# A change to a kernel

A Trainium2 kernel in Tile. Each change is traced through the code before it is run; then its result is given, and at the end why.

## The inputs

From the reference program:

~~~python
D_MODEL = 1024
BATCH = 1
SEQ = 512
DEPTH = 1
GRID_W = 64
CTX_LEN = 256
D_MIX = 2 * D_MODEL
SSD_WIDTH = D_MIX // 2
SSD_HEAD_DIM = 64
SSD_HEADS = SSD_WIDTH // SSD_HEAD_DIM
SSD_GROUPS = 2
SSD_HPG = SSD_HEADS // SSD_GROUPS
SSD_STATE = 128
SSD_CONV_CH = SSD_WIDTH + 2 * SSD_GROUPS * SSD_STATE
GDN_WIDTH = D_MIX - SSD_WIDTH
GDN_HEAD_DIM = 128
GDN_HEADS = GDN_WIDTH // GDN_HEAD_DIM
GDN_CONV_CH = 3 * GDN_WIDTH
N_DIR = 2
CONV_K = 5
CHUNK = 64
D_IN_PROJ = SSD_WIDTH + SSD_CONV_CH + N_DIR * SSD_HEADS + GDN_CONV_CH + GDN_WIDTH + 2 * N_DIR * GDN_HEADS
D_FF = ((8 * D_MODEL // 3 + 255) // 256) * 256
DEEPNORM_ALPHA = (2.0 * DEPTH) ** 0.25
DEEPNORM_BETA = (8.0 * DEPTH) ** -0.25
DT_MIN = 1e-3
DT_MAX = 1e-1
LN_EPS = 1e-5
RMS_EPS = 1e-6
kernel_name = "hymba_ssd_gdn_deepnorm_prefix_dit"
f32 = jnp.float32
_drawn_inputs = setup_inputs
def setup_inputs(seed: int = 0) -> dict:
    key = jax.random.key(seed)
    ks = iter(jax.random.split(key, 32))
    def nrm(shape, scale):
        return jax.random.normal(next(ks), shape, f32) * scale
    def dt_bias(shape):
        u = jax.random.uniform(next(ks), shape, f32)
        dt = jnp.exp(u * (math.log(DT_MAX) - math.log(DT_MIN)) + math.log(DT_MIN))
        return dt + jnp.log(-jnp.expm1(-dt))
    def a_log(shape):
        return jnp.log(jax.random.uniform(next(ks), shape, f32, 1.0, 16.0))
    L = DEPTH
    return {
        "x": nrm((BATCH, SEQ, D_MODEL), 1.0),
        "c": nrm((BATCH, D_MODEL), 1.0),
        "ctx": nrm((BATCH, CTX_LEN, D_MODEL), 1.0),
        "c_ctx": nrm((D_MODEL,), 1.0),
        "w_ada": nrm((L, D_MODEL, 6 * D_MODEL), D_MODEL ** -0.5),
        "b_ada": nrm((L, 6 * D_MODEL), 0.02),
        "w_in": nrm((L, D_MODEL, D_IN_PROJ), D_MODEL ** -0.5),
        "conv_w_ssd": nrm((L, CONV_K, SSD_CONV_CH), CONV_K ** -0.5),
        "conv_b_ssd": nrm((L, SSD_CONV_CH), 0.02),
        "dt_bias_ssd": dt_bias((L, N_DIR, SSD_HEADS)),
        "a_log_ssd": a_log((L, N_DIR, SSD_HEADS)),
        "d_skip_ssd": 1.0 + nrm((L, SSD_HEADS), 0.1),
        "norm_w_ssd": 1.0 + nrm((L, SSD_WIDTH), 0.1),
        "conv_w_gdn": nrm((L, CONV_K, GDN_CONV_CH), CONV_K ** -0.5),
        "dt_bias_gdn": dt_bias((L, N_DIR, GDN_HEADS)),
        "a_log_gdn": a_log((L, N_DIR, GDN_HEADS)),
        "norm_w_gdn": 1.0 + nrm((L, GDN_HEAD_DIM), 0.1),
        "w_out": nrm((L, D_MIX, D_MODEL), D_MIX ** -0.5 * DEEPNORM_BETA),
        "ln1_g": 1.0 + nrm((L, D_MODEL), 0.1),
        "ln1_b": nrm((L, D_MODEL), 0.02),
        "w_ffn_gate": nrm((L, D_MODEL, D_FF), D_MODEL ** -0.5),
        "w_ffn_up": nrm((L, D_MODEL, D_FF), D_MODEL ** -0.5),
        "w_ffn_down": nrm((L, D_FF, D_MODEL), D_FF ** -0.5 * DEEPNORM_BETA),
        "ln2_g": 1.0 + nrm((L, D_MODEL), 0.1),
        "ln2_b": nrm((L, D_MODEL), 0.02),
    }
def setup_inputs(seed=0):
    import zlib
    import numpy as np
    out = dict(_drawn_inputs(seed))
    spreads = {}
    factors = {'ctx': 3.531,
     'c_ctx': 2.747,
     'b_ada': 2.777,
     'conv_b_ssd': 8.0,
     'd_skip_ssd': 7.254,
     'norm_w_ssd': 2.721,
     'a_log_gdn': 12.173,
     'norm_w_gdn': 3.036,
     'ln1_b': 2.758,
     'ln2_b': 2.858}
    for name, (base, spread) in spreads.items():
        noise = np.random.default_rng([zlib.crc32(name.encode()), seed]).standard_normal(out[name].shape)
        drawn = base * np.exp(spread * noise) if base else spread * noise
        out[name] = __import__('jax').numpy.asarray(drawn.astype(out[name].dtype))
    for name, factor in factors.items():
        out[name] = (out[name] * factor).astype(out[name].dtype)
    return out
~~~

## The kernel

This version passes the check below. Parts that the changes do not touch are left out, as marked.

~~~python
import math
from contextlib import ExitStack
from itertools import chain
import concourse.bass as bass
import concourse.tile as tile
from concourse import mybir
from concourse._compat import with_exitstack
F32 = mybir.dt.float32
F32R = mybir.dt.float32r
AF = mybir.ActivationFunctionType
ALU = mybir.AluOpType
AX = mybir.AxisListType
D = 1024
SEQ = 512
CTX = 256
TOK = SEQ + CTX
KD = D // 128
DFF = 2816
KF = DFF // 128
BIG = 3.0e38
ALPHA = 2.0 ** 0.25
# ... lines 22 to 27 left out
STEPS = [(P_, 4), (P_, 5), (Q_, 5), (Q_, 4), (P_, 0), (P_, 1), (P_, 2), (P_, 3), (Q_, 3), (Q_, 2), (Q_, 1), (Q_, 0)]
# ... lines 29 to 34 left out
):
    nc = tc.nc
    V, S, G, T = nc.vector, nc.scalar, nc.gpsimd, nc.tensor
# ... lines 38 to 41 left out
    wp = ctx.enter_context(tc.tile_pool(name="wp", bufs=2))
    dram = ctx.enter_context(tc.tile_pool(name="dram", bufs=1, space=bass.MemoryType.DRAM))
    mmps = ctx.enter_context(ExitStack())
    psm = mmps.enter_context(tc.tile_pool(name="psm", bufs=3, space=bass.MemoryType.PSUM))
    psa = mmps.enter_context(tc.tile_pool(name="psa", bufs=1, space=bass.MemoryType.PSUM))
    pst_ = mmps.enter_context(tc.tile_pool(name="pst_", bufs=1, space=bass.MemoryType.PSUM))
    psc = mmps.enter_context(tc.tile_pool(name="psc", bufs=1, space=bass.MemoryType.PSUM))
    def pa(shape, name):
        return psa.tile(shape, F32, tag="pa", name=name)
    def ptp(shape, name):
        return pst_.tile(shape, F32, tag="tp", name=name)
    def pch(shape, name, tag):
        return psc.tile(shape, F32, tag=tag, name=name)
    ident = const.tile([128, 128], F32, name="ident")
    G.memset(ident, 0.0)
    G.affine_select(out=ident, in_=ident, compare_op=ALU.not_equal, fill=1.0, base=0,
                    pattern=[[-1, 128]], channel_multiplier=1)
# ... lines 59 to 61 left out
        G.affine_select(out=t, in_=t, compare_op=ALU.is_ge, fill=fill, base=0,
                        pattern=[[1 if upper else -1, n]], channel_multiplier=-1 if upper else 1)
# ... lines 64 to 70 left out
    V.tensor_copy(out=grd64[0:64, 0, :], in_=grd_f[0:64, 0:64])
    V.tensor_copy(out=grd64[64:128, 0, :], in_=grd_b[64:128, 64:128])
    V.tensor_copy(out=grd64[0:64, 1, :], in_=grd_b[0:64, 0:64])
    V.tensor_copy(out=grd64[64:128, 1, :], in_=grd_f[64:128, 64:128])
    V.tensor_copy(out=grdA[0:64, :], in_=grd_f[0:64, 0:64])
    V.tensor_copy(out=grdA[64:128, :], in_=grd_f[64:128, 64:128])
    below = const.tile([128, 128], mybir.dt.uint8, name="below")
    V.tensor_scalar(out=below, in0=grd_f, scalar1=0.0, scalar2=None, op0=ALU.is_lt)
    mhalf = const.tile([128, 64], F32, name="mhalf")
    G.memset(mhalf, -0.5)
    mixer = ctx.enter_context(ExitStack())
# ... lines 82 to 92 left out
    nw_gdn = vecs[:, 248:249]
    ln1c = vecs[:, 256:272].rearrange("p (a m) -> p a m", a=2)
    with tc.tile_pool(name="setup", bufs=1) as sp:
# ... lines 96 to 120 left out
        V.tensor_copy(out=vecs[:, 0:249], in_=pv[:, 0:249])
        V.tensor_copy(out=vecs[:, 256:272], in_=pv[:, 256:272])
        xT = sp.tile([128, KD, TOK], F32, name="xT")
        for k in range(KD):
            pt = psm.tile([128, 512], F32, tag="mm", name="pt")
            pt2 = psm.tile([128, 256], F32, tag="mm", name="pt2")
# ... lines 127 to 133 left out
        S.activation(out=s16, in_=c16, func=AF.Silu)
        pc = pa([128, 16], "pc")
        T.transpose(pc, s16, ident[0:16, 0:16])
        V.tensor_copy(out=sil, in_=pc)
        silc = const.tile([128, 8], F32, name="silc")
        V.tensor_copy(out=silc, in_=sil[:, 0:8])
# ... lines 140 to 151 left out
        V.tensor_tensor(out=mod.rearrange("p (g m) i -> p g m i", g=4),
                        in0=pmod.rearrange("p m (g r) -> p g m r", g=4)[:, :, :, 0:2],
                        in1=bada[:, 0:16].rearrange("p (g m) -> p g m", g=4).unsqueeze(3).to_broadcast([128, 4, 4, 2]),
                        op=ALU.add)
        V.tensor_scalar(out=mod[:, 8:16, :], in0=mod[:, 8:16, :], scalar1=1.0, scalar2=None, op0=ALU.add)
# ... lines 157 to 165 left out
    def load(src, kt=KD, n=128):
        w = wp.tile([128, kt, n], F32, tag="raw", bufs=3, name="raw")
        nc.sync.dma_start(out=w, in_=src)
        return w
    def split(raw, lo_eng):
        kt = raw.shape[1]
        n = raw.shape[2]
        hi = wp.tile([128, kt, n], F32R, tag="hi", bufs=2, name="hi")
        lo = wp.tile([128, kt, n], F32R, tag="lo", bufs=2, name="lo")
        S.copy(out=hi, in_=raw)
        lo_eng.tensor_tensor(out=lo, in0=raw, in1=hi.bitcast(F32), op=ALU.subtract)
        return hi, lo
    def mm3(ps, hi, lo, a_hi, a_lo, kt, first=True, last=True):
# ... lines 179 to 186 left out
    def proj(raw, with_ctx, lo_eng=G):
        hi, lo = split(raw, lo_eng)
        pl = psm.tile([128, SEQ], F32, tag="mm", name="pl")
        mm3(pl, hi, lo, *h_lat, KD)
        pcx = None
        if with_ctx:
            pcx = psm.tile([128, CTX], F32, tag="mm", name="pcx")
# ... lines 194 to 201 stand in the diff
        s = src[:, 0:SEQ].rearrange("p (c t) -> p c t", t=64)
        op(d[:, 0:8:2, :], s[:, 0:4, :])
# ... lines 204 to 228 left out
        S.activation(out=out, in_=in_, func=AF.Silu)
# ... lines 230 to 241 left out
    def spill_tok(srcT, nt, dst_d):
        dst = cv.tile([128, 6, 128], F32, tag="dst", name="dst")
        to_tok(srcT, nt, lambda t0, n, p: S.copy(out=dst[:, t0:t0 + n, :], in_=p))
        nc.scalar.dma_start(out=dst_d, in_=dst[:, 0:nt, :])
    def ssd_proj(g):
        pl, pcx = proj(load(win(XBC0 + 1024 + 128 * g, 128)), True)
        m = 8 + g
        bT = cv.tile([128, TOK], F32, tag="chT", name="bT")
        silu(bT, conv(pl, pcx, cw_ssd[:, :, m], cb_ssd[:, m:m + 1]))
        nc.scalar.dma_start(out=bT_d[g], in_=bT)
        spill_tok(bT, 6, bt_d[g])
        yield
        pl, pcx = proj(load(win(XBC0 + 1280 + 128 * g, 128)), False)
        m = 10 + g
        cT = cv.tile([128, TOK], F32, tag="chT", name="cT")[:, 0:SEQ]
        silu(cT, conv(pl, None, cw_ssd[:, :, m], cb_ssd[:, m:m + 1])[:, 0:SEQ])
        nc.scalar.dma_start(out=cT_d[g], in_=cT)
        yield
        for i in range(4):
            m = 4 * g + i
            pl, pcx = proj(load(win(XBC0 + 128 * m, 128)), True)
            xsT = cv.tile([128, TOK], F32, tag="chT", name="xsT")
            silu(xsT, conv(pl, pcx, cw_ssd[:, :, m], cb_ssd[:, m:m + 1]))
            spill_tok(xsT, 6, xt_d[g, :, :, i * 128:(i + 1) * 128])
            yield
    def z_proj(g):
        for i in range(4):
            pl, _ = proj(load(win(Z0 + 512 * g + 128 * i, 128)), False)
            zT = cv.tile([128, TOK], F32, tag="chT", name="zT")[:, 0:SEQ]
            silu(zT, pl)
            spill_tok(zT, 4, zt_d[g, :, :, i * 128:(i + 1) * 128])
            yield
    def ssd_load(g, pool):
        r = {"xtok": pool.tile([128, 6, 512], F32, name="xtok"), "bT": pool.tile([128, TOK], F32, name="bT"),
             "cT": pool.tile([128, SEQ], F32, name="cT"), "btok": pool.tile([128, 6, 128], F32, name="btok")}
        for nm, src in (("btok", bt_d), ("xtok", xt_d), ("bT", bT_d), ("cT", cT_d)):
            nc.sync.dma_start(out=r[nm], in_=src[g])
        return r
    def b3(ap, n):
        return ap.unsqueeze(2).to_broadcast([ap.shape[0], ap.shape[1], n])
    def ssd_states(g, r):
        xtok, btok, bT, cT = r["xtok"], r["btok"], r["bT"], r["cT"]
# ... lines 284 to 290 stand in the diff
        cbd = sd.tile([128, 4], F32, tag="cbd", name="cbd")
        cf = sd.tile([128, 4, 8], F32, tag="cf", name="cf")
        for t in range(4):
            jk = sd.tile([128, 128], F32, tag="jk", name="jk")
            V.tensor_tensor(out=jk, in0=cbt[:, t, :], in1=ident, op=ALU.mult)
            S.activation(out=jk, in_=jk, func=AF.Copy, accum_out=cbd[:, t:t + 1])
        V.tensor_tensor(out=cf, in0=dtc[:, 0:4, 16 + 8 * g:24 + 8 * g], in1=b3(cbd, 8), op=ALU.mult)
        V.tensor_tensor(out=cf, in0=cf, in1=bcv[:, 96 + 8 * g:104 + 8 * g].unsqueeze(1).to_broadcast([128, 4, 8]), op=ALU.add)
# ... lines 299 to 302 left out
        orders = ([4, 5, 0, 1, 2, 3], [5, 4, 3, 2, 1, 0])
        for i in range(6):
# ... lines 305 to 311 stand in the diff
                                    in1=b3(eacs[:, d, t, hs], 64), op=ALU.mult)
                    G.tensor_tensor(out=yacc[:, t, :], in0=yacc[:, t, :], in1=yo, op=ALU.add)
                if i == 5:
                    continue
# ... lines 316 to 322 stand in the diff
                    S.copy(out=new, in_=pst)
                else:
# ... lines 325 to 330 left out
    def ssd_intra(g, r):
# ... lines 332 to 335 left out
        for t in range(4):
# ... lines 337 to 348 left out
            V.tensor_tensor(out=rf, in0=rf, in1=cbt[:, t, :].unsqueeze(1).to_broadcast([128, 8, 128]), op=ALU.mult)
            G.tensor_tensor(out=rb, in0=rf, in1=b3(dtc[:, t, 16 + 8 * g:24 + 8 * g], 128), op=ALU.mult)
# ... lines 351 to 362 stand in the diff
        ss = sd.tile([128, 4], F32, tag="ss", name="ss")
        for t in range(4):
            G.tensor_tensor(out=yacc[:, t, :], in0=yacc[:, t, :], in1=zt[:, t, :], op=ALU.mult)
            S.activation(out=zt[:, t, :], in_=yacc[:, t, :], func=AF.Square, accum_out=ss[:, t:t + 1])
        V.tensor_scalar(out=ss, in0=ss, scalar1=1.0 / 512, scalar2=RMS_EPS, op0=ALU.mult, op1=ALU.add)
        G.tensor_tensor(out=ss, in0=ss, in1=mhalf[:, 0:4], op=ALU.pow)
# ... lines 369 to 384 stand in the diff
    o_d = dram.tile([4, 128, 4, 2, 128], F32, name="o_d")
    ssq = const.tile([128, 8, 4], F32, name="ssq")
# ... lines 387 to 409 left out
    def gdn_proj(hg):
        for i in range(2):
            h = 2 * hg + i
            for nm, m in (("k", 8 + h), ("v", 16 + h), ("q", h)):
                pl, pcx = proj(load(win(QKV0 + 128 * m, 128)), nm != "q")
                acc = conv(pl, pcx, cw_gdn[:, :, m], None)
                src = cv.tile([128, 6, 128], F32, tag="chT", name="src")
                perm_silu(acc, halves(src[:, 0:4, :]), None if nm == "q" else halves(src[:, 4:6, :]))
                if nm == "q":
                    nc.scalar.dma_start(out=qT_d[h], in_=src[:, 0:4, :])
                    def ev(pt):
                        for j in range(4):
                            jk = cv.tile([128, 128], F32, tag="junk", bufs=1, name="jk")
                            S.activation(out=jk, in_=pt[:, j, :], func=AF.Square, accum_out=ssq[:, h, j:j + 1])
                    pairs_to_tok(src, 4, ev)
                else:
                    dst = cv.tile([128, 6, 128], F32, tag="dst", name="dst")
                    pairs_to_tok(src[:, 0:4, :], 4, lambda pt: S.copy(out=dst[:, 0:4, :], in_=pt))
                    pairs_to_tok(src[:, 4:6, :], 2, lambda pt: S.copy(out=dst[:, 4:6, :], in_=pt))
                    if nm == "k":
                        nc.scalar.dma_start(out=kT_d[h], in_=src)
                        for j in range(6):
                            jk = cv.tile([128, 128], F32, tag="junk", bufs=1, name="jk")
                            S.activation(out=jk, in_=dst[:, j, :], func=AF.Square, accum_out=ssk[:, h, j:j + 1])
                    nc.scalar.dma_start(out=(kt_d if nm == "k" else vt_d)[h], in_=dst)
                yield
    def gdn_load(hg):
        r = {"k": gp.tile([128, 2, 6, 128], F32, tag="kl", bufs=2, name="kl"),
             "q": gp.tile([128, 2, 4, 128], F32, tag="ql", bufs=2, name="ql")}
        nc.sync.dma_start(out=r["k"], in_=kT_d[2 * hg:2 * hg + 2].rearrange("h p j t -> p h j t"))
        nc.sync.dma_start(out=r["q"], in_=qT_d[2 * hg:2 * hg + 2].rearrange("h p j t -> p h j t"))
        return r
    def gdn_prep(hg, r):
        hs = slice(2 * hg, 2 * hg + 2)
        n0 = 24 * hg
        sk = ssk[:, hs]
        r2 = gd.tile([128, 2, 6], F32, tag="r2", bufs=2, name="r2")
        V.tensor_scalar(out=sk, in0=sk, scalar1=RMS_EPS, scalar2=None, op0=ALU.add)
        G.tensor_tensor(out=r2, in0=sk, in1=mhalf[:, 0:12].rearrange("p (a b) -> p a b", a=2), op=ALU.pow)
        rb2 = r2.unsqueeze(2).to_broadcast([128, 2, 2, 6])
        beta = lb[:, 1, hs]
        c1 = gd.tile([128, 2, 2, 6], F32, tag="c1", bufs=2, name="c1")
        ee = gd.tile([128, 2, 2, 6], F32, tag="ee", bufs=2, name="ee")
        cn = gd.tile([128, 2, 2, 6], F32, tag="cn", bufs=2, name="cn")
        fl = "p h y j -> p (h y j)"
        V.tensor_tensor(out=c1, in0=rb2, in1=beta, op=ALU.mult)
        V.tensor_tensor(out=ee, in0=c1, in1=rb2, op=ALU.mult)
# ... lines 457 to 464 left out
        S.copy(out=er, in_=pe)
        e_d = dram.tile([2, 24, 64], F32, tag="e_d", bufs=2, name="e_d")
        for hf in range(2):
            nc.scalar.dma_start(out=e_d[hf], in_=er[:, 64 * hf:64 * hf + 64])
        at = gd.tile([128, 32, 64], F32, tag="at", name="at")
        G.memset(at[:, 24:32, :], 0.0)
        a24 = at[:, 0:24, :]
        for hf in range(2):
            nc.sync.dma_start(out=a24[64 * hf:64 * hf + 64].rearrange("p n t -> p (n t)"),
                                in_=g_d[1, hf, n0:n0 + 24].rearrange("n t -> (n t)").unsqueeze(0).to_broadcast([64, 24 * 64]))
        V.tensor_tensor(out=a24, in0=a24, in1=b3(gsc[:, n0:n0 + 24], 64), op=ALU.subtract)
        V.tensor_tensor(out=a24, in0=a24, in1=grdA.unsqueeze(1).to_broadcast([128, 24, 64]), op=ALU.min)
        qk = gd.tile([128, 2, 2, 4, 64], F32, tag="qk", bufs=2, name="qk")
        for hf in range(2):
# ... lines 479 to 486 left out
        S.activation(out=a24, in_=a24, func=AF.Exp)
        S.activation(out=qk, in_=qk, func=AF.Exp)
        a5 = a24.rearrange("p (h y j) t -> p h y j t", h=2, y=2)
        eb = gd.tile([128, 12, 64], F32, tag="s1", name="eb")
        for hf in range(2):
            ty = hf
            nc.sync.dma_start(out=eb[64 * hf:64 * hf + 64].rearrange("p (h j) t -> p h j t", h=2),
                                in_=e_d[hf].rearrange("(h y j) t -> h y j t", h=2, y=2)[:, ty].unsqueeze(0).to_broadcast([64, 2, 6, 64]))
            ps = slice(64 * hf, 64 * hf + 64)
# ... lines 496 to 501 stand in the diff
            for j in range(4):
                for hf in range(2):
                    ps = slice(64 * hf, 64 * hf + 64)
# ... lines 505 to 511 left out
            V.tensor_tensor(out=a5[:, i, :, 0:4, :], in0=a5[:, i, :, 0:4, :],
                            in1=pk[:, :, 0, :].unsqueeze(1).to_broadcast([128, 2, 4, 64]), op=ALU.mult)
            V.tensor_tensor(out=a5[:, i, :, 4:6, :], in0=a5[:, i, :, 4:6, :],
                            in1=pkc.unsqueeze(1).to_broadcast([128, 2, 2, 64]), op=ALU.mult)
# ... lines 516 to 521 stand in the diff
            S.copy(out=at[qs, :, 0:32], in_=at[qs, :, 32:64])
        V.transpose(out=us.rearrange("p a b -> p b a"), in_=at[:, :, 0:32].rearrange("p n b -> p b n"))
        rr = gd.tile([128, 32, 32], F32, tag="s2", name="rr")
        G.memset(rr, 0.0)
        G.memset(rr.rearrange("p a b -> p (a b)")[:, 0:1024:33], 1.0)
        for c in range(31, 0, -1):
            tm = gd.tile([128, 32, 32], F32, tag="s3", name="tm")
            w = 32 - c
# ... lines 530 to 578 stand in the diff
        lo, up = slice(0, 64), slice(64, 128)
        for si, (ty, j) in enumerate(STEPS):
            lat = j < 4
            first, last = si == 0, si == len(STEPS) - 1
            dirs = (0, 1) if ty == P_ else (1, 0)
            vs = gd.tile([128, 2, 128], F32, tag="vs", bufs=3, name="vs")
# ... lines 585 to 604 left out
                V.scalar_tensor_tensor(out=rhs[i], in0=pc[i][:, 0, :], scalar=r["cn"][:, i, ty, j:j + 1], in1=vs[:, i, :],
                                       op0=ALU.mult, op1=ALU.add)
# ... lines 607 to 612 left out
            for i in range(2):
                if not last:
                    if i == 0:
                        pDs = psc.tile([128, 2, 2, 128], F32, tag="pD", name="pD")
                    pD = pDs[:, i]
# ... lines 618 to 627 left out
                if lat:
                    u[i] = gd.tile([128, 128], F32, tag=f"u{i}", bufs=2, name="u")
                    S.copy(out=u[i], in_=pc[i][:, 1, :])
                    for hf, ps in enumerate((lo, up)):
                        T.matmul(pc[i][ps, 2, :], qg[:, i, ps], st[i][:, dirs[hf], :], start=True, stop=False)
                        T.matmul(pc[i][ps, 2, :], r["qk"][ps, i, ty, j, :], u[i][ps, :], start=False, stop=True)
                    S.copy(out=oacc[:, j, i, :] if ty == P_ else oq[:, i, :], in_=pc[i][:, 2, :])
                if not last:
# ... lines 636 to 642 stand in the diff
        perm_silu(pl, halves(gT), None)
        pt = ptp([128, 4, 128], "pgt")
        for j in range(4):
            T.transpose(pt[:, j, :], gT[:, j, :], ident)
# ... lines 647 to 653 stand in the diff
            for j in range(4):
                S.activation(out=jk, in_=oacc[:, j, i, :], func=AF.Square, accum_out=f[:, i, j:j + 1])
        fs = gd.tile([128, 2, 4], F32, tag="fs", name="fs")
        hs = slice(2 * hg, 2 * hg + 2)
        V.tensor_scalar(out=fs, in0=ssq[:, hs, :], scalar1=RMS_EPS, scalar2=128.0 * RMS_EPS, op0=ALU.add, op1=ALU.mult)
        V.scalar_tensor_tensor(out=f, in0=f, scalar=1.0 / 128, in1=fs, op0=ALU.mult, op1=ALU.add)
        G.tensor_tensor(out=f, in0=f, in1=mhalf[:, 0:8].rearrange("p (a b) -> p a b", a=2), op=ALU.pow)
        for i in range(2):
            h = 2 * hg + i
            gt = gd.tile([128, 4, 128], F32, tag="fx", name="gt")
            nc.sync.dma_start(out=gt, in_=gate_d[h])
            pT = pch([128, 8, 64], "poT", "c0")
            for j in range(4):
                V.scalar_tensor_tensor(out=oacc[:, j, i, :], in0=oacc[:, j, i, :], scalar=f[:, i, j:j + 1], in1=gt[:, j, :],
# ... lines 668 to 673 stand in the diff
            dump(f"yT{8 + h}", yT)
    def run(*gens):
        for g_ in gens:
            for _ in g_:
                pass
    def weave(*parts):
        live = [[0.5 / n, n, g_] for g_, n in parts]
        while live:
            e = min(live, key=lambda x_: x_[0])
            try:
                next(e[2])
# ... lines 685 to 691 stand in the diff
    cum_b = tri("cum_b", 1.0, 0.0, 128, False, sm)
    cumP = sm.tile([128, 128], F32, name="cumP")
# ... lines 694 to 696 left out
    for t_ in (cumP, cumQ, one_l, one_u):
# ... lines 698 to 700 left out
    V.tensor_copy(out=cumP[0:64, 0:64], in_=cum_f[0:64, 0:64])
    V.tensor_copy(out=cumP[64:128, 64:128], in_=cum_b[64:128, 64:128])
    V.tensor_copy(out=cumQ[0:64, 0:64], in_=cum_b[0:64, 0:64])
    V.tensor_copy(out=cumQ[64:128, 64:128], in_=cum_f[64:128, 64:128])
    raws = wp.tile([128, KD, 128], F32, tag="raw", bufs=3, name="raws")
# ... lines 706 to 709 left out
    R = cv.tile([128, TOK], F32, tag="chT", name="R")[0:64]
    S.copy(out=R[:, 0:SEQ], in_=ps_l[0:64, :])
    V.tensor_copy(out=R[:, SEQ:TOK], in_=ps_c[0:64, :])
# ... lines 713 to 722 left out
    S.activation(out=aex, in_=bcv[:, 48:96], func=AF.Exp)
    V.tensor_scalar(out=aex, in0=aex, scalar1=-1.0, scalar2=None, op0=ALU.mult)
# ... lines 725 to 733 left out
    V.tensor_tensor(out=xs_[:, :, 0:32], in0=pn[:, :, 0:32],
                    in1=bcv[:, 0:32].unsqueeze(1).to_broadcast([128, 6, 32]), op=ALU.add)
    V.tensor_tensor(out=xs_[:, :, 32:48], in0=pp[:, :, 48:64],
                    in1=bcv[:, 32:48].unsqueeze(1).to_broadcast([128, 6, 16]), op=ALU.add)
# ... lines 738 to 831 left out
    for d in range(2):
        par = pa([64, 128], "par")
        T.transpose(par, acs[:, d, 0:4, :].rearrange("p t h -> p (t h)"), ident)
        arw = sm.tile([64, 128], F32, tag="arw", bufs=2, name="arw")
# ... lines 836 to 862 stand in the diff
        return t
    def pch1(shape, name):
        return pch(shape, name, "c1")
    def ada_segment(pool, seg, row, pst):
        acc = pool.tile([128, D], F32, tag="aacc", name="aacc")
        for k in range(KD):
            w = pool.tile([128, D], F32, tag="wa2", bufs=2, name="wa2")
            nc.sync.dma_start(out=w, in_=w_ada[0, k * 128:(k + 1) * 128, seg * D:(seg + 1) * D])
            if k == 0:
                V.tensor_scalar(out=acc, in0=w, scalar1=silc[:, 0:1], scalar2=None, op0=ALU.mult)
            else:
                V.scalar_tensor_tensor(out=acc, in0=w, scalar=silc[:, k:k + 1], in1=acc, op0=ALU.mult, op1=ALU.add)
        if isinstance(row, int):
            pb = pst([128, 8], "pb8")
            for m in range(8):
                T.matmul(pb[:, m:m + 1], acc[:, m * 128:(m + 1) * 128], ones[:, 0:1], start=True, stop=True)
            V.tensor_tensor(out=mod2[:, row], in0=pb, in1=bada[:, 8 * seg:8 * seg + 8], op=ALU.add)
        else:
            for n in range(2):
# ... lines 882 to 914 stand in the diff
        S.copy(out=hi, in_=raw)
        eng.tensor_tensor(out=lo, in0=raw, in1=hi.bitcast(F32), op=ALU.subtract)
    def load_act(pool, kk):
        raw = wp.tile([128, SEQ], F32, tag="raw", bufs=3, name="yraw")
        nc.sync.dma_start(out=raw, in_=yT_d[kk])
        hi = pool.tile([128, SEQ], F32R, tag="yhi", bufs=2, name="yhi")
        lo = pool.tile([128, SEQ], F32R, tag="ylo", bufs=2, name="ylo")
        split_to(raw, hi, lo, G)
        return hi, lo
    def mmt(ps, ahi, alo, whi, wlo, first, last):
        T.matmul(ps, ahi, whi, start=first, stop=False)
        T.matmul(ps, ahi, wlo, start=False, stop=False)
        T.matmul(ps, alo, whi, start=False, stop=last)
    def tok(t):
        return slice(t * 128, (t + 1) * 128)
# ... lines 930 to 946 stand in the diff
        mv = post.tile([128, 2], F32, tag="bmv", bufs=2, name="bmv")
        V.bn_aggr(out=mv, in_=st.rearrange("p a b -> p (a b)"))
        rs = post.tile([128, 1], F32, tag="brs", bufs=2, name="brs")
        V.tensor_scalar(out=rs, in0=mv[:, 1:2], scalar1=LN_EPS, scalar2=None, op0=ALU.add)
        G.tensor_tensor(out=rs, in0=rs, in1=mhalf[:, 0:1], op=ALU.pow)
# ... lines 952 to 960 stand in the diff
    tmc = post.tile([128, 8], F32, name="tmc")
# ... lines 962 to 986 stand in the diff
        stats(t, 0, st[t])
    for t in range(4):
        pw = psm.tile([128, 512], F32, tag="mm", name="pw")
        for kk in range(4):
            whi, wlo = wres[kk // 2]
# ... lines 992 to 998 left out
        for k4 in range(2):
# ... lines 1000 to 1009 left out
            G.tensor_tensor(out=h2lo[:, 4 * k4:4 * k4 + 4, tok(t)], in0=hb, in1=h2hi[:, 4 * k4:4 * k4 + 4, tok(t)].bitcast(F32),
                            op=ALU.subtract)
    f2s.close()
# ... lines 1013 to 1020 stand in the diff
        return split(load(wsrc[0].rearrange("(k p) c -> p k c", p=128)[:, :, m * 128:(m + 1) * 128]), G)
    def ffn_mm(ps, hl, a, b):
        mm3(ps[:, a:b], *hl, [h2hi[:, k, a:b] for k in range(KD)], [h2lo[:, k, a:b] for k in range(KD)], KD)
    for m in range(KF):
# ... lines 1025 to 1032 left out
        S.copy(out=guhi[:, m, :], in_=sg)
        V.tensor_tensor(out=gulo[:, m, :], in0=sg, in1=guhi[:, m, :].bitcast(F32), op=ALU.subtract)
# ... lines 1035 to 1041 stand in the diff
            for t in range(4):
                V.tensor_tensor(out=x1[:, t, :], in0=x1[:, t, :], in1=lnr[0], op=ALU.mult)
                V.tensor_tensor(out=x1[:, t, :], in0=x1[:, t, :], in1=lnr[1], op=ALU.add)
# ... lines 1045 to 1051 stand in the diff
        held = []
        for kk in range(0, KF, 2):
            keep = n == 1 and kk >= KF - RES
            whi, wlo = slab(w_ffn_down[0], kk, n * 512, g2, rp if keep else wp, RES // 2 if keep else 2)
# ... lines 1056 to 1077 left out
def kernel(**inputs):
# ... lines 1079 to 1085 left out
    for name in _INS:
        a = _np.ascontiguousarray(inputs[name])
        arrays[f"in_{name}_dram"] = a
        args.append(nc.dram_tensor(f"in_{name}_dram", a.shape, _mybir.dt.from_np(a.dtype), kind="ExternalInput").ap())
    for i, (shape, dtype) in enumerate(_OUTS):
        dt = _mybir.dt.from_np(_np.dtype(dtype))
        args.append(nc.dram_tensor(f"out_{i}_dram", shape, dt, kind="ExternalOutput").ap())
# ... lines 1093 to 1096 left out
~~~

## The check

Each version is built for the chip and then run in the instruction-level simulator with its race detector on. The run must end, and the outputs must be finite and agree with the reference within bounds. A version can fail by a data race, a semaphore race, a deadlock, NaN or inf, wrong values, a read of memory that it has not written, or a refusal by the build. The simulator fills memory that was never written with NaN and refuses most reads of bytes that still belong to an earlier tile. Tile gives a tile its slot at its first write; tiles of one tag take their slots in the order in which the code first writes them, while other ready work may be reordered; a deadlock over slots is found when the kernel is built.

## Change 1, to the kernel above

~~~diff
--- before.py
+++ after.py
@@ -194,8 +194,8 @@
             mm3(pcx, hi, lo, *h_ctx, KD)
         return pl, pcx
     cv = hstack.enter_context(tc.tile_pool(name="cv", bufs=2, side="right"))
-    gd = mixer.enter_context(tc.tile_pool(name="gd", bufs=1))
-    gp = mixer.enter_context(tc.tile_pool(name="gp", bufs=1))
+    ssd_stack = ctx.enter_context(ExitStack())
+    sd = ssd_stack.enter_context(tc.tile_pool(name="sd", bufs=1))
     yT_d = dram.tile([16, 128, SEQ], F32, name="yT_d")
     def permuted(op, dst, src, with_ctx, dctx=None, sctx=None):
         d = dst[:, 0:SEQ].rearrange("p (c t) -> p c t", t=64)
@@ -284,7 +284,7 @@
         hs = slice(8 * g, 8 * g + 8)
         x4 = xtok.rearrange("p t (h c) -> p t h c", h=8)
         cbt = r["cbt"] = sd.tile([128, 4, 128], F32, tag="cbt", name="cbt")
-        pcb = ptp([128, 4, 128], "pcb")
+        pcb = pa([128, 4, 128], "pcb")
         for t in range(4):
             T.matmul(pcb[:, t, :], bT[:, t * 128:(t + 1) * 128], cT[:, t * 128:(t + 1) * 128], start=True, stop=True)
         S.copy(out=cbt, in_=pcb)
@@ -305,7 +305,7 @@
             for d in range(2):
                 t = orders[d][i]
                 if t < 4:
-                    po = ptp([128, 512], "po")
+                    po = pch([128, 512], "po", "c0")
                     T.matmul(po, cT[:, t * 128:(t + 1) * 128], cur[d], start=True, stop=True)
                     yo = sd.tile([128, 512], F32, tag="yo", bufs=2, name="yo")
                     V.tensor_tensor(out=yo.rearrange("p (h c) -> p h c", h=8), in0=po.rearrange("p (h c) -> p h c", h=8),
@@ -316,7 +316,7 @@
                 xw = sd.tile([128, 512], F32, tag="xw", bufs=2, name="xw")
                 V.tensor_tensor(out=xw.rearrange("p (h c) -> p h c", h=8), in0=x4[:, t],
                                 in1=b3(wdt[:, d, t, hs], 64), op=ALU.mult)
-                pst = psm.tile([128, 512], F32, tag="mm", name="pst")
+                pst = pch([128, 512], "pst", "c1")
                 T.matmul(pst, btok[:, t, :], xw, start=True, stop=True)
                 new = sd.tile([128, 512], F32, tag=f"st{d}", bufs=2, name="state")
                 if cur[d] is None:
@@ -351,12 +351,12 @@
             for j in range(8):
                 S.activation(out=rf[:, j, :], in_=rf[:, j, :], func=AF.Copy, scale=dtc[:, t, 8 * g + j:8 * g + j + 1])
             V.copy_predicated(rf, msk, rb)
-            pd = psm.tile([128, 512], F32, tag="mm", name="pd")
+            pd = pch([128, 512], "pd", "pD")
             for j in range(8):
                 T.matmul(pd[:, j * 64:(j + 1) * 64], rf[:, j, :], x4[:, t, j, :], start=True, stop=True)
             V.tensor_tensor(out=yacc[:, t, :], in0=yacc[:, t, :], in1=pd, op=ALU.add)
             yield
-    def ssd_finish(g, r, keep=None):
+    def ssd_finish(g, r):
         yacc = r["yacc"]
         zt = sd.tile([128, 4, 512], F32, tag="zt", name="zt")
         nc.sync.dma_start(out=zt, in_=zt_d[g])
@@ -369,16 +369,11 @@
         for t in range(4):
             V.tensor_scalar(out=yacc[:, t, :], in0=yacc[:, t, :], scalar1=ss[:, t:t + 1], scalar2=None, op0=ALU.mult)
         for i in range(4):
-            py = psm.tile([128, 4, 128], F32, tag="mm", name="py")
+            py = pa([128, 4, 128], "py")
             for t in range(4):
                 T.transpose(py[:, t, :], yacc[:, t, i * 128:(i + 1) * 128], ident)
             py = py.rearrange("p t c -> p (t c)")
             w = nw_ssd[:, 4 * g + i:4 * g + i + 1]
-            if keep is not None:
-                S.activation(out=keep[:, i, 0], in_=py, func=AF.Copy, scale=w)
-                V.scalar_tensor_tensor(out=keep[:, i, 1], in0=py, scalar=w, in1=keep[:, i, 0].bitcast(F32),
-                                       op0=ALU.mult, op1=ALU.subtract)
-                continue
             yT = sd.tile([128, SEQ], F32, tag="yT", bufs=2, name="yT")
             S.activation(out=yT, in_=py, func=AF.Copy, scale=w)
             nc.scalar.dma_start(out=yT_d[4 * g + i], in_=yT)
@@ -496,6 +491,7 @@
             for i in range(2):
                 G.tensor_tensor(out=a5[ps, i, ty], in0=a5[ps, i, ty], in1=eb[ps, 6 * i:6 * i + 6, :], op=ALU.mult)
                 G.tensor_tensor(out=a5[ps, i, 1 - ty], in0=a5[ps, i, 1 - ty], in1=b3(ee[ps, i, 1 - ty, :], 64), op=ALU.mult)
+        yield
         for i in range(2):
             kl, kc, ql = r["k"][:, i, 0:4], r["k"][:, i, 4:6], r["q"][:, i]
             pk = pa([128, 4, 2, 64], "pk")
@@ -516,6 +512,7 @@
             V.tensor_tensor(out=qk[:, i], in0=qk[:, i],
                             in1=pk[:, :, 1, :].unsqueeze(1).to_broadcast([128, 2, 4, 64]), op=ALU.mult)
         r["qk"] = qk
+        yield
         us = gd.tile([128, 32, 32], F32, tag="s1", name="us")
         for q in (1, 3):
             qs = slice(32 * q, 32 * q + 32)
@@ -530,49 +527,59 @@
             V.tensor_tensor(out=tm[:, 0:c, 0:w], in0=us[:, 0:c, c:c + 1].to_broadcast([128, c, w]),
                             in1=rr[:, c:c + 1, c:32].to_broadcast([128, c, w]), op=ALU.mult)
             V.tensor_tensor(out=rr[:, 0:c, c:32], in0=rr[:, 0:c, c:32], in1=tm[:, 0:c, 0:w], op=ALU.subtract)
+            if c % 8 == 0:
+                yield
         rx = gd.tile([128, 32, 32], F32, tag="s1", name="rx")
         ry = gd.tile([128, 32, 32], F32, tag="s3", name="ry")
         V.transpose(out=rx.rearrange("p n b -> p b n"), in_=rr.rearrange("p a b -> p b a"))
         V.transpose(out=ry.rearrange("p n a -> p a n"), in_=rr)
-        yt = gd.tile([128, 24, 32], F32, tag="s2", name="yt")
+        yield
         tt = gd.tile([128, 24, 64], F32, tag="tt", bufs=2, name="tt")
         G.memset(tt, 0.0)
-        for b0 in (0, 12):
-            py = pa([128, 12, 32], "py1")
-            for n in range(b0, b0 + 12):
-                for hf in range(2):
-                    s0, s1 = slice(64 * hf, 64 * hf + 32), slice(64 * hf + 32, 64 * hf + 64)
-                    T.matmul(py[s1, n - b0, :], at[s0, n, 32:64], ry[s0, n, :], start=True, stop=True)
+        t4 = tt.rearrange("p (h y j) t -> p h y j t", h=2, y=2)
+        def n4(t, ty):
+            return t.rearrange("p (h y j) t -> p h y j t", h=2, y=2)[:, :, ty]
+        for ty in range(2):
+            for hf in range(2):
+                s0, s1 = slice(64 * hf, 64 * hf + 32), slice(64 * hf + 32, 64 * hf + 64)
+                src = n4((rx if ty == hf else ry)[:, 0:24, :], ty)
+                G.tensor_copy(out=t4[s0, :, ty, :, 0:32], in_=src[s0])
+                S.copy(out=t4[s1, :, ty, :, 32:64], in_=src[s1])
+        yt = gd.tile([128, 24, 32], F32, tag="s2", name="yt")
+        py = pa([128, 12, 32], "py1")
+        for n in range(24):
+            for hf in range(2):
+                s0, s1 = slice(64 * hf, 64 * hf + 32), slice(64 * hf + 32, 64 * hf + 64)
+                T.matmul(py[s1 if n < 12 else s0, n % 12, :], at[s0, n, 32:64], ry[s0, n, :], start=True, stop=True,
+                         tile_position=(64 * hf, 64 * hf + (32 if n < 12 else 0)))
+        for hf in range(2):
+            s0, s1 = slice(64 * hf, 64 * hf + 32), slice(64 * hf + 32, 64 * hf + 64)
+            S.activation(out=yt[s1, 0:12, :], in_=py[s1], func=AF.Copy, scale=-1.0)
+            V.tensor_scalar(out=yt[s1, 12:24, :], in0=py[s0], scalar1=-1.0, scalar2=None, op0=ALU.mult)
+        yield
+        p2 = pa([128, 12, 32], "p2")
+        for n in range(24):
+            ty = (n // 6) % 2
             for hf in range(2):
                 s1 = slice(64 * hf + 32, 64 * hf + 64)
-                S.activation(out=yt[s1, b0:b0 + 12, :], in_=py[s1], func=AF.Copy, scale=-1.0)
-            p2 = pa([128, 12, 32], "p2")
-            for n in range(b0, b0 + 12):
-                ty = (n // 6) % 2
-                for hf in range(2):
-                    s0, s1 = slice(64 * hf, 64 * hf + 32), slice(64 * hf + 32, 64 * hf + 64)
-                    if ty == hf:
-                        T.matmul(p2[s0, n - b0, :], yt[s1, n, :], rx[s1, n, :], start=True, stop=True)
-                    else:
-                        T.matmul(p2[s1, n - b0, :], rx[s1, n, :], yt[s1, n, :], start=True, stop=True)
-            for ty in range(2):
-                a, b = b0 + 6 * ty, b0 + 6 * ty + 6
-                for hf in range(2):
-                    s0, s1 = slice(64 * hf, 64 * hf + 32), slice(64 * hf + 32, 64 * hf + 64)
-                    src = rx if ty == hf else ry
-                    S.copy(out=tt[s0, a:b, 0:32], in_=src[s0, a:b, :])
-                    S.copy(out=tt[s1, a:b, 32:64], in_=src[s1, a:b, :])
-                    if ty == hf:
-                        S.copy(out=tt[s0, a:b, 32:64], in_=p2[s0, 6 * ty:6 * ty + 6, :])
-                    else:
-                        S.copy(out=tt[s1, a:b, 0:32], in_=p2[s1, 6 * ty:6 * ty + 6, :])
+                low = (ty == hf) == (n < 12)
+                dst = slice(64 * hf, 64 * hf + 32) if low else s1
+                l, rr_ = (yt, rx) if ty == hf else (rx, yt)
+                T.matmul(p2[dst, n % 12, :], l[s1, n, :], rr_[s1, n, :], start=True, stop=True,
+                         tile_position=(64 * hf + 32, dst.start))
+        for ty in range(2):
+            for hf in range(2):
+                s0, s1 = slice(64 * hf, 64 * hf + 32), slice(64 * hf + 32, 64 * hf + 64)
+                nat, oth = (s0, s1) if ty == hf else (s1, s0)
+                c0 = 32 if ty == hf else 0
+                S.copy(out=tt[nat, 6 * ty:6 * ty + 6, c0:c0 + 32], in_=p2[nat, 6 * ty:6 * ty + 6, :])
+                V.tensor_copy(out=tt[nat, 12 + 6 * ty:18 + 6 * ty, c0:c0 + 32], in_=p2[oth, 6 * ty:6 * ty + 6, :])
         V.tensor_tensor(out=tt, in0=tt, in1=b3(c1.rearrange(fl), 64), op=ALU.mult)
         r["tt"] = tt.rearrange("p (h y j) t -> p h y j t", h=2, y=2)
-        return r
     def gdn_chain(hg, r):
         n0 = 24 * hg
         hs = slice(2 * hg, 2 * hg + 2)
-        oacc = gd.tile([128, 4, 2, 128], F32, tag="oacc", name="oacc")
+        oacc = r["o"] = gd.tile([128, 4, 2, 128], F32, tag="oacc", name="oacc")
         w4 = wend[:, n0:n0 + 24].rearrange("p (h y j) -> p h y j", h=2, y=2)
         d5 = decl.rearrange("p a (h y j) -> p a h y j", h=8, y=2)
         st = [None, None]
@@ -636,7 +643,7 @@
                     st[i] = new
             if lat and ty == Q_:
                 G.tensor_tensor(out=oacc[:, j], in0=oacc[:, j], in1=oq, op=ALU.add)
-        return oacc
+            yield
     def gate_proj(h):
         pl, _ = proj(load(win(GATE0 + 128 * h, 128)), False)
         gT = cv.tile([128, 4, 128], F32, tag="chT", name="gT")
@@ -647,7 +654,7 @@
         gt = cv.tile([128, 4, 128], F32, tag="dst", name="gt")
         S.copy(out=gt, in_=pt)
         nc.scalar.dma_start(out=gate_d[h], in_=gt)
-    def gdn_finish(hg, oacc):
+    def gdn_finish(hg, oacc, keep=None):
         f = gd.tile([128, 2, 4], F32, tag="f", name="f")
         jk = gd.tile([128, 128], F32, tag="fx", name="jk")
         for i in range(2):
@@ -668,6 +675,11 @@
                                        op0=ALU.mult, op1=ALU.mult)
                 T.transpose(pT[:, j:8 - j:7 - 2 * j, :], oacc[:, j, i, :], ident)
             pT = pT.rearrange("p c t -> p (c t)")
+            if keep is not None:
+                S.activation(out=keep[:, i, 0], in_=pT, func=AF.Copy, scale=nw_gdn)
+                V.scalar_tensor_tensor(out=keep[:, i, 1], in0=pT, scalar=nw_gdn, in1=keep[:, i, 0].bitcast(F32),
+                                       op0=ALU.mult, op1=ALU.subtract)
+                continue
             yT = gd.tile([128, SEQ], F32, tag="fx", name="oT")
             S.activation(out=yT, in_=pT, func=AF.Copy, scale=nw_gdn)
             nc.scalar.dma_start(out=yT_d[8 + h], in_=yT)
@@ -685,7 +697,7 @@
                 e[0] += 1.0 / e[1]
             except StopIteration:
                 live.remove(e)
-    run(gdn_proj(0))
+    run(ssd_proj(0))
     smstack = ctx.enter_context(ExitStack())
     sm = smstack.enter_context(tc.tile_pool(name="sm", bufs=1))
     cum_f = tri("cum_f", 1.0, 0.0, 128, True, sm)
@@ -836,27 +848,48 @@
         V.tensor_copy(out=arw, in_=par)
         nc.sync.dma_start(out=a_d[d].rearrange("t h l -> (t h) l"), in_=arw)
     smstack.close()
-    kdz = [gd.tile([128, 2, 2, 128], F32, name=f"kdz{i}") for i in range(3)]
-    for t_ in kdz:
-        G.memset(t_, 0.0)
     def gates(a, b):
         for h in range(a, b):
             gate_proj(h)
             yield
-    R = gdn_load(0)
-    gdn_prep(0, R)
+    S0 = ssd_load(0, sd)
+    weave((chain(ssd_proj(1), z_proj(0)), 10), (chain(ssd_states(0, S0), ssd_intra(0, S0)), 10))
+    ssd_finish(0, S0)
+    S1 = ssd_load(1, sd)
+    weave((chain(z_proj(1), gdn_proj(0)), 10), (chain(ssd_states(1, S1), ssd_intra(1, S1)), 10))
+    ssd_finish(1, S1)
+    ssd_stack.close()
+    if stop <= 2:
+        return
+    gd = mixer.enter_context(tc.tile_pool(name="gd", bufs=1))
+    gp = mixer.enter_context(tc.tile_pool(name="gp", bufs=1))
+    kdz = [gd.tile([128, 2, 2, 128], F32, name=f"kdz{i}") for i in range(3)]
+    for t_ in kdz:
+        G.memset(t_, 0.0)
+    R = [gdn_load(0)]
+    run(gdn_prep(0, R[0]))
     run(gdn_proj(1))
-    fills = [chain(gdn_proj(2), gates(0, 2), ssd_proj(0)), chain(gdn_proj(3), gates(2, 4), ssd_proj(1)),
-             chain(gates(4, 6), z_proj(0)), chain(gates(6, 8), z_proj(1))]
+    fills = [gdn_proj(2), gdn_proj(3), chain(gates(0, 4)), gates(4, 8)]
+    ohl = None
     for hg in range(4):
-        oa = gdn_chain(hg, R)
+        run(gdn_chain(hg, R[hg]))
         if hg < 3:
-            R = gdn_load(hg + 1)
-            gdn_prep(hg + 1, R)
-        run(fills[hg])
-        if hg == 3:
+            R.append(gdn_load(hg + 1))
+            run(gdn_prep(hg + 1, R[hg + 1]))
+        if hg < 2:
+            run(fills[hg])
+        if hg == 1:
+            run(gates(0, 8))
             hstack.close()
-        gdn_finish(hg, oa)
+            post = ctx.enter_context(tc.tile_pool(name="post", bufs=1, side="right"))
+            x1 = post.tile([128, 4, D], F32, name="x1")
+            mod2 = post.tile([128, 2, 8], F32, name="mod2")
+            f1 = ctx.enter_context(ExitStack())
+            fp = f1.enter_context(tc.tile_pool(name="fp", bufs=1, side="right"))
+            ohl = fp.tile([128, 2, 2, SEQ], F32R, name="ohl")
+            gdn_finish(0, R[0]["o"])
+        if hg:
+            gdn_finish(hg, R[hg]["o"], ohl if hg == 3 else None)
     def bc_row(pool, nm, src):
         t = pool.tile([128, D], F32, tag=nm, name=nm)
         nc.sync.dma_start(out=t, in_=src.to_broadcast([128, D]))
@@ -882,33 +915,13 @@
                 pb = pst([128, 512], "pb")
                 T.matmul(pb, ones, acc[:, n * 512:(n + 1) * 512], start=True, stop=True)
                 V.tensor_tensor(out=row[:, n * 512:(n + 1) * 512], in0=row[:, n * 512:(n + 1) * 512], in1=pb, op=ALU.add)
-    ssd_stack = ctx.enter_context(ExitStack())
-    sd = ssd_stack.enter_context(tc.tile_pool(name="sd", bufs=1, side="right"))
-    S0 = ssd_load(0, sd)
-    run(ssd_states(0, S0), ssd_intra(0, S0))
-    ssd_finish(0, S0)
-    mixer.close()
-    post = ctx.enter_context(tc.tile_pool(name="post", bufs=1))
-    x1 = post.tile([128, 4, D], F32, name="x1")
-    for t in range(4):
-        nc.sync.dma_start(out=x1[:, t, :], in_=x[0, t * 128:(t + 1) * 128, :])
-    mod2 = post.tile([128, 2, 8], F32, name="mod2")
-    f1 = ctx.enter_context(ExitStack())
-    fp = f1.enter_context(tc.tile_pool(name="fp", bufs=1))
-    yhl = fp.tile([128, 4, 2, SEQ], F32R, name="yhl")
-    S1 = ssd_load(1, fp)
-    run(ssd_states(1, S1), ssd_intra(1, S1))
-    ssd_finish(1, S1, yhl)
-    if stop <= 3:
-        return
-    g1 = bc_row(fp, "g1", b_ada[:, 2 * D:3 * D])
-    ada_segment(fp, 2, g1, pch1)
     def slab(w2d, k0, n0, gate, pool, nb):
         raw = wp.tile([128, 2, 512], F32, tag="raw", bufs=3, name="raw")
         nc.sync.dma_start(out=raw, in_=w2d[k0 * 128:(k0 + 2) * 128, n0:n0 + 512].rearrange("(k p) c -> p k c", p=128))
         hi = pool.tile([128, 2, 512], F32R, tag="hi", bufs=nb, name="whi")
         lo = pool.tile([128, 2, 512], F32R, tag="lo", bufs=nb, name="wlo")
-        V.tensor_tensor(out=raw, in0=raw, in1=gate[:, n0:n0 + 512].unsqueeze(1).to_broadcast([128, 2, 512]), op=ALU.mult)
+        if gate is not None:
+            V.tensor_tensor(out=raw, in0=raw, in1=gate[:, n0:n0 + 512].unsqueeze(1).to_broadcast([128, 2, 512]), op=ALU.mult)
         split_to(raw, hi, lo, G)
         return hi, lo
     def split_to(raw, hi, lo, eng):
@@ -930,17 +943,20 @@
     def add_x1(ps, t, n):
         xs = x1[:, t, n * 512:(n + 1) * 512]
         V.tensor_tensor(out=xs, in0=xs, in1=ps, op=ALU.add)
-    def out_part(k0, k1):
+    def out_part(k0, k1, first):
         for n in range(2):
-            pss = [pch([128, 512], "pw", g_) for g_ in ("c0", "c1", "pD")] + [pa([128, 512], "pw")]
+            pss = [psm.tile([128, 512], F32, tag="mm", name="pw") for _ in range(3)] + [ptp([128, 512], "pw")]
             for kk in range(k0, k1, 2):
-                whi, wlo = slab(w_out[0], kk, n * 512, g1, wp, 2)
+                whi, wlo = slab(w_out[0], kk, n * 512, None, wp, 2)
                 for q in range(2):
                     yhi, ylo = load_act(fp, kk + q)
                     for t in range(4):
                         mmt(pss[t], yhi[:, tok(t)], ylo[:, tok(t)], whi[:, q], wlo[:, q], kk + q == k0, kk + q == k1 - 1)
             for t in range(4):
-                add_x1(pss[t], t, n)
+                if first:
+                    S.copy(out=x1[:, t, n * 512:(n + 1) * 512], in_=pss[t])
+                else:
+                    add_x1(pss[t], t, n)
     def stats(t, n, st):
         V.bn_stats(out=st[:, n, :], in_=x1[:, t, n * 512:(n + 1) * 512])
     def rstd(st):
@@ -952,9 +968,9 @@
         return mv[:, 0:1], rs
     def stat_tile():
         return post.tile([128, 2, 6], F32, tag="bst", bufs=4, name="bst")
-    for t in range(4):
-        V.tensor_scalar(out=x1[:, t, :], in0=x1[:, t, :], scalar1=ALPHA, scalar2=None, op0=ALU.mult)
-    out_part(8, 16)
+    out_part(0, 8, True)
+    g1 = bc_row(fp, "g1", b_ada[:, 2 * D:3 * D])
+    ada_segment(fp, 2, g1, pch1)
     ada_segment(fp, 3, 1, pch1)
     ada_segment(fp, 4, 0, pch1)
     V.tensor_scalar(out=mod2[:, 0], in0=mod2[:, 0], scalar1=1.0, scalar2=None, op0=ALU.add)
@@ -962,25 +978,38 @@
     V.tensor_tensor(out=tmc, in0=ln1c[:, 1], in1=mod2[:, 0], op=ALU.mult)
     V.tensor_tensor(out=mod2[:, 1], in0=mod2[:, 1], in1=tmc, op=ALU.add)
     V.tensor_tensor(out=mod2[:, 0], in0=mod2[:, 0], in1=ln1c[:, 0], op=ALU.mult)
-    out_part(0, 4)
-    ssd_stack.close()
+    out_part(8, 12, False)
+    for t in range(4):
+        xr = fp.tile([128, D], F32, tag="aacc", name="xr")
+        nc.sync.dma_start(out=xr, in_=x[0, t * 128:(t + 1) * 128, :])
+        V.tensor_tensor(out=x1[:, t, :], in0=x1[:, t, :], in1=g1, op=ALU.mult)
+        V.scalar_tensor_tensor(out=x1[:, t, :], in0=xr, scalar=ALPHA, in1=x1[:, t, :], op0=ALU.mult, op1=ALU.add)
+    mixer.close()
     mmps.close()
     psm = ctx.enter_context(tc.tile_pool(name="psm2", bufs=5, space=bass.MemoryType.PSUM))
     psa = ctx.enter_context(tc.tile_pool(name="psa2", bufs=3, space=bass.MemoryType.PSUM))
     h2s = ctx.enter_context(ExitStack())
-    h2p = h2s.enter_context(tc.tile_pool(name="h2p", bufs=1, side="right"))
+    h2p = h2s.enter_context(tc.tile_pool(name="h2p", bufs=1))
     h2hi = h2p.tile([128, KD, SEQ], F32R, name="h2hi")
     h2lo = h2p.tile([128, KD, SEQ], F32R, name="h2lo")
     f2s = ctx.enter_context(ExitStack())
-    fq2 = f2s.enter_context(tc.tile_pool(name="fp2", bufs=1, side="right"))
-    om = [(yhl[:, i, 0], yhl[:, i, 1]) for i in range(4)]
+    fq2 = f2s.enter_context(tc.tile_pool(name="fp2", bufs=1))
+    om = []
+    for kk in (12, 13):
+        hi = fq2.tile([128, SEQ], F32R, tag=f"ohi{kk}", name="ohi")
+        lo = fq2.tile([128, SEQ], F32R, tag=f"olo{kk}", name="olo")
+        raw = wp.tile([128, SEQ], F32, tag="raw", bufs=3, name="yraw")
+        nc.sync.dma_start(out=raw, in_=yT_d[kk])
+        split_to(raw, hi, lo, G)
+        om.append((hi, lo))
+    om += [(ohl[:, i, 0], ohl[:, i, 1]) for i in range(2)]
     pss = [psm.tile([128, 512], F32, tag="mm", name="pw") for _ in range(4)]
     for kk in range(0, 4, 2):
-        whi, wlo = slab(w_out[0], 4 + kk, 0, g1, wp, 2)
+        whi, wlo = slab(w_out[0], 12 + kk, 0, g1, wp, 2)
         for q in range(2):
             for t in range(4):
                 mmt(pss[t], om[kk + q][0][:, tok(t)], om[kk + q][1][:, tok(t)], whi[:, q], wlo[:, q], kk + q == 0, kk + q == 3)
-    wres = [slab(w_out[0], 4 + kk, 512, g1, fq2, 2) for kk in range(0, 4, 2)]
+    wres = [slab(w_out[0], 12 + kk, 512, g1, fq2, 2) for kk in range(0, 4, 2)]
     st = [stat_tile() for _ in range(4)]
     for t in range(4):
         add_x1(pss[t], t, 0)
@@ -1013,8 +1042,8 @@
     f1.close()
     def paf(shape, name):
         return psa.tile(shape, F32, tag="pa", name=name)
-    dn = ctx.enter_context(tc.tile_pool(name="dn", bufs=1))
-    fq = ctx.enter_context(tc.tile_pool(name="fq", bufs=1))
+    dn = ctx.enter_context(tc.tile_pool(name="dn", bufs=1, side="right"))
+    fq = ctx.enter_context(tc.tile_pool(name="fq", bufs=1, side="right"))
     guhi = fq.tile([128, KF, SEQ], F32R, name="guhi")
     gulo = fq.tile([128, KF, SEQ], F32R, name="gulo")
     def ffn_slab(wsrc, m):
@@ -1035,7 +1064,7 @@
         if m == 2:
             g2 = bc_row(dn, "g2", b_ada[:, 5 * D:6 * D])
             lnr = [bc_row(dn, "ln0", ln1_g), bc_row(dn, "ln1", ln1_b)]
-            with tc.tile_pool(name="ad5", bufs=1) as ad5:
+            with tc.tile_pool(name="ad5", bufs=1, side="right") as ad5:
                 ada_segment(ad5, 5, g2, paf)
             for r_ in lnr:
                 V.tensor_scalar(out=r_, in0=r_, scalar1=ALPHA, scalar2=None, op0=ALU.mult)
@@ -1045,7 +1074,7 @@
             lnr = [bc_row(dn, "ln0", ln2_g), bc_row(dn, "ln1", ln2_b)]
     h2s.close()
     RES = 8
-    rp = ctx.enter_context(tc.tile_pool(name="rp", bufs=1, side="right"))
+    rp = ctx.enter_context(tc.tile_pool(name="rp", bufs=1))
     st = [stat_tile() for _ in range(4)]
     for n in range(2):
         pss = [psm.tile([128, 512], F32, tag="mm", name="pd2") for _ in range(4)]
~~~

### Trace

**Step 1. The hunks, in order.**
- 194: `gd` and `gp` are no longer opened here. `sd` (bufs=1, left) opens on `ssd_stack`.
- 284, 305, 316, 351: PSUM tiles of the SSD part move to `pa`, "c0", "c1" and "pD".
- 351 and 369: `ssd_finish` loses `keep`; `py` moves to `pa`.
- 496, 516: `yield`s are added in `gdn_prep`.
- 530: the inverse assembly now uses one `py` and one `p2` for 24 blocks, with `tile_position`.
- 530 tail: `oacc = r["o"] = gd.tile(..., tag="oacc")`.
- 636, 647, 668: `gdn_chain` yields; `gdn_finish` gains `keep`.
- 685: `ssd_proj(0)` runs first.
- 836: new driver order, with `weave`, `gd`/`gp` opened late, `post` and `fp` on the right, and `gdn_finish(0)` moved into the pass `hg == 1`.
- 882 to 1045: the out projection is split 0-8, 8-12, 12-16; the gate is applied later; pool sides are swapped.

**Step 2. PSUM banks.** `psm` takes 3 banks, `psa` 1, `pst_` 1, and `psc` one each for "c0", "c1", "pD": 8 in all. The new SSD tiles are [128, 512] F32, 2048 bytes, one bank each. No tag is added, so the count holds.

**Step 3. SSD data order.** Who writes what `ssd_load(0, sd)` reads? `run(ssd_proj(0))` writes `bT_d[0]`, `cT_d[0]`, `bt_d[0]`, `xt_d[0]` earlier. `zt_d[0]` comes from `z_proj(0)` in the first weave, before `ssd_finish(0, S0)`. Group 1 has `ssd_proj(1)` in the first weave and `z_proj(1)` in the second. `S1` reuses the single `xtok` slot, but the last use of `S0` is `ssd_finish(0, S0)`, which is traced before `ssd_load(1, sd)`. That order is sound.

**Step 4. Inverse blocks, `py`.** For n=0, hf=0: rows 0-31 feed partitions 32-63, column 0, position (0, 32). For n=12, hf=1: rows 64-95 feed partitions 64-95, column 0, position (64, 64). For n=23, hf=0: partitions 0-31, column 11. Do two row tiles meet in one bank and quadrant? Quadrants 0 and 1 are written only from row tile 0, and quadrants 2 and 3 only from row tile 64. The Trainium skill's PSUM page makes the hazard a matter of bank and quadrant, so they are disjoint. Each matmul is a single `start=True, stop=True`, so cleared bits lose no sum. `yt[s1, 12:24]` is read from `py[s0]`, which matches.

**Step 5. Inverse blocks, `p2`.** For n=0, ty=0, hf=0: `low` is true, dst is partitions 0-31, `l, rr_ = yt, rx`. The old code had the same product there. For n=12, ty=0, hf=0: `low` is false, dst is 32-63, column 0; the evacuation reads `p2[oth, 0:6]` with `oth = s1` into `tt[s0, 12:18, 32:64]`. For n=23, ty=1, hf=1: dst is `s1`, column 11, and the read is `oth = s1`, columns 6 to 11. The destinations agree with the old ones. The Pool copy `G.tensor_copy(out=t4[s0, ...], in_=src[s0])` touches SBUF only, which is legal for GpSimd.

**Step 6. `oacc` lifetime.** `oacc` lies in `gd`, opened with bufs=1, and its tile call gives no `bufs`. There is one slot. In the old loop, `gdn_finish(hg, oa)` closed every pass, before the next `gdn_chain`. Now:
- hg=0: `run(gdn_chain(0, R[0]))` writes `oacc` of group 0. `if hg:` is false, so no finish is traced.
- hg=1: `run(gdn_chain(1, R[1]))` creates `oacc` of group 1 under the same tag and writes it by `S.copy(out=oacc[:, j, i, :] ...)`. Only afterwards come the gates and `gdn_finish(0, R[0]["o"])`, which reads and also rewrites group 0's tile.

So the first write of group 1's `oacc` must wait for group 0's release, and that release waits for all accessors, `gdn_finish(0)` among them.

**Step 7. Can the scheduler hoist `gdn_finish(0)` ahead of chain 1's write?** Its gate data comes from `run(gates(0, 8))`, which does not itself need `oacc`, so a hoist looks possible at first. But the finish needs `pT = pch([128, 8, 64], "poT", "c0")`, with `psc` at bufs=1, and the transposes into that tile read `oacc` of group 0. Tiles of one tag are first written in code order, so `poT` follows every "c0" tile of chain 1. The allocation of `pc[i]` is left out. However, `psc` has room for three banks only, "pD" is used for `pDs`, and `pc[0]` and `pc[1]` are both live in a step. They fit nowhere but "c0" and "c1" unless the other PSUM pools hold them, and `pa` and `tp` have one bank each. With that reading, a latent step's `pc[i]` is freed only after `S.copy(out=oacc[:, j, i, :] ..., in_=pc[i][:, 2, :])`. The cycle is: that copy waits for `oacc` of group 0, whose release waits for the transposes into `poT`, which wait for "c0", which waits for that copy.

**Step 8. Does `pc` in another tag break the cycle?** If it sat in `pa`, `tp` or "mm", the gates would close the loop for at least `tp` and "mm": `gate_proj` uses `ptp([128, 4, 128], "pgt")` and `psm` through `proj`, both after chain 1, and `gdn_finish(0)` reads `gate_d[h]`. The stall is thus robust against most guesses about the hidden lines.

**Step 9. Later passes.** For hg=2 the finish of group 1 is already traced, and chain 2 is followed at once by its own finish; only the pair 0/1 overlaps.

**Step 10. Remaining places.** Heads 6 and 7 go to `ohl`, and chunks 12 and 13 are read from `yT_d`, written by `gdn_finish(2)`; so 12-15 are complete. `x1` is first written by `S.copy` in `out_part(0, 8, True)`, then adds 8-11, then is multiplied by `g1` with ALPHA times x added; the last slabs carry `g1` themselves. The algebra agrees. Pools close in stack order on each side: `f1` above `post` on the right, and `f2s` above `h2s` on the left. Space cannot be totalled, because the constant, `sm` and hidden `sd` tiles are unseen; the visible `sd` tiles stand in for comparable `gd` and `gp` tiles.

**Step 11. Weighing.** The single-slot `oacc`, held for a finish that now follows the next chain's writes, forms a slot cycle on every schedule. Wrong values from overwriting are not expected, since the slot is not handed over before its last accessor. The forecast is a deadlock found while the kernel is built. A space refusal is a lesser possibility.

Verdict before the run: it deadlocks (chance of passing: 4 in 100).

### Result

The version deadlocked.

~~~text
DeadlockException: Deadlock detected!
Tile tt_7619 (needed by I-7620, InstMemset from kernel.py::538) is waiting for a slot of tag 'tt' (without tag= or offset=, a tile's tag is its name) of pool 'gd' (bufs=2); all of that tag's slots are held by tt_4502, tt_5833.
Tile qk_7443 (needed by I-7444, InstDMACopy from kernel.py::475) is waiting for a slot of tag 'qk' (without tag= or offset=, a tile's tag is its name) of pool 'gd' (bufs=2); all of that tag's slots are held by qk_4326, qk_5657.
Tile fs_7751 (needed by I-7752, InstTensorScalarPtr from kernel.py::665) is waiting for a slot of tag 'fs' (without tag= or offset=, a tile's tag is its name) of pool 'gd' (bufs=1); all of that tag's slots are held by fs_6870.
Tile kl_7416 (needed by I-7418, InstDMACopy from kernel.py::434) is waiting for a slot of tag 'kl' (without tag= or offset=, a tile's tag is its name) of pool 'gp' (bufs=2); all of that tag's slots are held by kl_4299, kl_5630.
Tile cn_7425 (needed by I-7428, InstTensorScalarPtr from kernel.py::453) is waiting for a slot of tag 'cn' (without tag= or offset=, a tile's tag is its name) of pool 'gd' (bufs=2); all of that tag's slots are held by cn_4308, cn_5639.
Tile ql_7417 (needed by I-7419, InstDMACopy from kernel.py::435) is waiting for a slot of tag 'ql' (without tag= or offset=, a tile's tag is its name) of pool 'gp' (bufs=2); all of that tag's slots are held by ql_4300, ql_5631.
Tile vs_5439 (needed by I-5440, InstDMACopy from kernel.py::592) is waiting for a slot of tag 'vs' (without tag= or offset=, a tile's tag is its name) of pool 'gd' (bufs=3); all of that tag's slots are held by vs_5289, vs_5339, vs_5389.
Tile pc_5296 (needed by I-5297, InstMatmult from kernel.py::610) is waiting for a slot of tag 'c0' of pool 'psc' (bufs=1); all of that tag's slots are held by pc_5246.
[cut]
~~~

## Trying a fix

Steps 6 and 7 found it. The printed line pc_5296, waiting for 'c0' held by pc_5246, fits chain 1 stalled at a latent step; the cut list shows no 'oacc' line. A repair can supply a second `oacc` slot, keeping the deferred finish where the change put it.

~~~diff
--- before.py
+++ after.py
@@ -580,5 +580,5 @@
         n0 = 24 * hg
         hs = slice(2 * hg, 2 * hg + 2)
-        oacc = r["o"] = gd.tile([128, 4, 2, 128], F32, tag="oacc", name="oacc")
+        oacc = r["o"] = gd.tile([128, 4, 2, 128], F32, tag="oacc", bufs=2, name="oacc")
         w4 = wend[:, n0:n0 + 24].rearrange("p (h y j) -> p h y j", h=2, y=2)
         d5 = decl.rearrange("p a (h y j) -> p a h y j", h=8, y=2)
~~~

Chains 0 and 1 then hold separate slots, and chain 2 reuses one only after `gdn_finish(0)`, already traced. The cost is 4 KiB per partition in `gd`, which no longer stands beside the `sm` pool, so space is likely. The later out projection and swapped pool sides could hide a second fault; a pass is still more likely than not. Chance of passing: 77 in 100.

The patched version passed the check.

The patched version passed the check; it was not run on a chip. The run confirms the cure: with a second slot the finish of group 0 can follow chain 1 as the change placed it. The forecast's worries over space and over the later code did not come true. Nothing of the change is given up; the price is the 4 KiB per partition, and no order is added.

## Why change 1 failed

Two rules of Tile decide: a slot passes on only after the last accessor of its tile, and tiles of one tag are first written in code order. Before the change, each pass ended with `gdn_finish(hg, oa)` ahead of the next `gdn_chain`, so one `oacc` slot was enough. The condition `if hg:` and the later finish took that protection away.

On a chip. The build stops while the instructions are being ordered, so no program exists and nothing reaches a chip.

The trace in hindsight. The trace's forecast was right. Step 6 decided it, and step 7 gave the closing edge.

Step 7 rested on left-out lines for the tag of `pc`; the message, which shows a `pc` tile holding `c0`, settles that. Step 8's alternatives (`tp`, "mm") were a guess and are moot. Step 10 could not total the space; the patched version was built with a second `oacc` slot, so it suffices.

Step 4's count is right (row tile 0 writes quadrants 0 and 1, row tile 64 quadrants 2 and 3). It leaves out that the PSUM page of the Trainium skill also quotes a per-bank warning for different row tiles, beside its measured collision per bank and quadrant. Those lines stand in the patched version, which passed the check but was not run on a chip, so the pass does not settle that warning.

Step 9 is inexact: chain 2 is not followed at once by its own finish, since `gdn_load(3)` and `run(gdn_prep(3, R[3]))` are traced between them. Its conclusion, that only the pair 0/1 overlaps, stands. No second fault showed.

To carry over. When a consumer is moved past the next iteration of its producer, count the slots of the tile it reads, and check whether the consumer's own scratch tag is first written after that iteration's tiles of the same tag.
